# A change to a kernel

A Trainium2 kernel in Tile. Each change is traced through the code before it is run; then its result is given, and at the end why.

## The inputs

From the reference program:

~~~python
D_MODEL = 1024
BATCH = 1
SEQ = 256
DEPTH = 2
N_EVEN = (DEPTH + 1) // 2
N_ODD = DEPTH // 2
POOL_WINDOWS = (2, 4, 8, 16)
POOL_GROUPS = len(POOL_WINDOWS)
POOL_GROUP_DIM = D_MODEL // POOL_GROUPS
SSM_EXPAND = 2
SSM_D_INNER = SSM_EXPAND * D_MODEL
SSM_HEAD_DIM = 64
SSM_N_HEADS = SSM_D_INNER // SSM_HEAD_DIM
SSM_N_GROUPS = 8
SSM_HEADS_PER_GROUP = SSM_N_HEADS // SSM_N_GROUPS
SSM_D_STATE = 128
SSM_CONV = 4
SSM_CHUNK = 128
SSM_BC_DIM = SSM_N_GROUPS * SSM_D_STATE
SSM_CONV_DIM = SSM_D_INNER + 2 * SSM_BC_DIM
SSM_IN_DIM = SSM_D_INNER + SSM_CONV_DIM + SSM_N_HEADS
D_FF_DENSE = 2816
N_EXPERTS = 8
TOP_K = 2
D_FF_EXPERT = 3584
NORM_EPS = 1e-6
SSM_NORM_EPS = 1e-5
DT_MIN = 1e-3
DT_MAX = 1e-1
kernel_name = "hybrid_pool_ssd_moe_trunk"
_drawn_inputs = setup_inputs
def setup_inputs(seed: int = 0) -> dict:
    key = jax.random.key(seed)
    ks = jax.random.split(key, 32)
    f32 = jnp.float32
    def nrm(k, shape, fan_in):
        return jax.random.normal(k, shape, f32) * (fan_in ** -0.5)
    def gain(k, shape):
        return 1.0 + 0.1 * jax.random.normal(k, shape, f32)
    dt0 = jnp.exp(jax.random.uniform(ks[14], (N_ODD, SSM_N_HEADS), f32)
                  * (np.log(DT_MAX) - np.log(DT_MIN)) + np.log(DT_MIN))
    dt_bias = dt0 + jnp.log(-jnp.expm1(-dt0))
    return {
        "x": jax.random.normal(ks[0], (BATCH, SEQ, D_MODEL), f32),
        "pool_norm_w": gain(ks[1], (N_EVEN, D_MODEL)),
        "pool_w": nrm(ks[2], (N_EVEN, POOL_GROUPS, POOL_GROUP_DIM, POOL_GROUP_DIM), POOL_GROUP_DIM),
        "pool_scale": 0.5 + 0.05 * jax.random.normal(ks[3], (N_EVEN, D_MODEL), f32),
        "dense_norm_w": gain(ks[4], (N_EVEN, D_MODEL)),
        "dense_w_gate": nrm(ks[5], (N_EVEN, D_MODEL, D_FF_DENSE), D_MODEL),
        "dense_w_up": nrm(ks[6], (N_EVEN, D_MODEL, D_FF_DENSE), D_MODEL),
        "dense_w_down": nrm(ks[7], (N_EVEN, D_FF_DENSE, D_MODEL), D_FF_DENSE),
        "ssd_norm_w": gain(ks[8], (N_ODD, D_MODEL)),
        "ssd_w_in": nrm(ks[9], (N_ODD, D_MODEL, SSM_IN_DIM), D_MODEL),
        "ssd_conv_w": 0.5 * jax.random.normal(ks[10], (N_ODD, SSM_CONV, SSM_CONV_DIM), f32),
        "ssd_conv_b": 0.02 * jax.random.normal(ks[11], (N_ODD, SSM_CONV_DIM), f32),
        "ssd_dt_bias": dt_bias,
        "ssd_a_log": jnp.log(jax.random.uniform(ks[12], (N_ODD, SSM_N_HEADS), f32, 1.0, 16.0)),
        "ssd_d": gain(ks[13], (N_ODD, SSM_N_HEADS)),
        "ssd_gate_norm_w": gain(ks[15], (N_ODD, SSM_D_INNER)),
        "ssd_w_out": nrm(ks[16], (N_ODD, SSM_D_INNER, D_MODEL), SSM_D_INNER),
        "moe_norm_w": gain(ks[17], (N_ODD, D_MODEL)),
        "moe_w_router": nrm(ks[18], (N_ODD, D_MODEL, N_EXPERTS), D_MODEL),
        "moe_w_gate": nrm(ks[19], (N_ODD, N_EXPERTS, D_MODEL, D_FF_EXPERT), D_MODEL),
        "moe_w_up": nrm(ks[20], (N_ODD, N_EXPERTS, D_MODEL, D_FF_EXPERT), D_MODEL),
        "moe_w_down": nrm(ks[21], (N_ODD, N_EXPERTS, D_FF_EXPERT, D_MODEL), D_FF_EXPERT),
        "final_norm_w": gain(ks[22], (D_MODEL,)),
    }
def setup_inputs(seed=0):
    import zlib
    import numpy as np
    out = dict(_drawn_inputs(seed))
    spreads = {}
    factors = {}
    for name, (base, spread) in spreads.items():
        noise = np.random.default_rng([zlib.crc32(name.encode()), seed]).standard_normal(out[name].shape)
        drawn = base * np.exp(spread * noise) if base else spread * noise
        out[name] = __import__('jax').numpy.asarray(drawn.astype(out[name].dtype))
    for name, factor in factors.items():
        out[name] = (out[name] * factor).astype(out[name].dtype)
    return out
~~~

## The kernel

This version passes the check below. Parts that the changes do not touch are left out, as marked.

~~~python
from contextlib import ExitStack
import concourse.bass as bass
import concourse.tile as tile
from concourse import mybir
from concourse._compat import with_exitstack
F32 = mybir.dt.float32
F32R = mybir.dt.float32r
BF16 = mybir.dt.bfloat16
I32 = mybir.dt.int32
AF = mybir.ActivationFunctionType
ALU = mybir.AluOpType
AX = mybir.AxisListType
P = 128
D = 1024
T = 256
WINDOWS = (2, 4, 8, 16)
NFD = 11
NPAIR = 4
NE = 8
NFB = 7
NEG = -1e30
C_PN, C_GN, C_CB, C_CW, C_DTB, C_AL, C_MN, C_RT = 0, 8, 24, 56, 184, 185, 186, 194
C_ID = 258
C_IOTA, C_INV, C_TRI8 = C_ID + 128, C_ID + 256, C_ID + 320
NCOL = C_ID + 384
B_ID, B_NEG, B_TRI, B_ONE, B_SEL = 0, 128, 256, 384, 512
NBF = 544
NU = 17
NQ = 13
NQA = 15
NU2 = 5
NWARM = 16
class Stream:
    def __init__(self, nc, unit, chunks):
        self.nc, self.chunks = nc, chunks
        self.pools, self.of, self.cur, self.total, self.clock = [], {}, [], 0, 0
        self.add_pool(unit, NU)
        self.nd = self.ns = self.nu = 0
        self.raw, self.parts = {}, {}
        self.used = self.live = self.reserve = 0
        self.look = 2
        self.pool_every = 0
    def add_pool(self, pool, n):
        self.pools.append((pool, [0] * n))
        self.total += n
    def get(self, shape, dt=F32):
# ... lines 47 to 49 left out
        times.pop(0)
        t = pool.tile(shape, dt, tag="u", name="u")
        self.of[id(t)] = (t, times)
        return t
    def put(self, *tiles):
        for t in tiles:
            self.clock += 1
            self.of.pop(id(t))[1].append(self.clock)
            self.used -= 1
    def pump(self, to=1 << 30):
        while self.nd < min(len(self.chunks), to):
            if self.total - self.used <= max(0, self.look + 1 - self.live) + 1 + self.reserve:
                break
            src, scale = self.chunks[self.nd]
            t = self.get([P, src.shape[-1]])
# ... lines 65 to 67 left out
    def ahead(self, to):
        while self.ns < min(to, len(self.chunks)):
            i = self.ns
            src, scale = self.chunks[i]
            n = src.shape[-1]
            if i not in self.raw:
                self.pump(i + 1)
            raw = self.raw.pop(i)
            hi, lo = self.get([P, n], F32R), self.get([P, n], F32R)
            for p, s in enumerate(range(0, n, D)):
                c = slice(s, s + D)
                if scale is None:
                    self.nc.scalar.activation(hi[:, c], raw[:, c], AF.Copy)
                    on_pool = p == 1 and self.pool_every and i % self.pool_every == 0
                    eng = self.nc.gpsimd if on_pool else self.nc.vector
                    eng.tensor_sub(lo[:, c], raw[:, c], hi.bitcast(F32)[:, c])
# ... lines 84 to 93 left out
    def next(self, k, look=None):
        self.ahead(self.nu + 1 + (self.look if look is None else look))
        hi, lo = self.parts.pop(self.nu)
        self.cur.append((hi, lo))
        self.nu += 1
        return (hi.rearrange("p (k f) -> p k f", k=k), lo.rearrange("p (k f) -> p k f", k=k))
    def done(self, n=1):
        for _ in range(n):
            self.put(*self.cur.pop(0))
        self.live -= n
        self.pump()
@with_exitstack
def trunk_kernel(ctx, tc, x, cols, bands, cbf, rows, dskip, poolw, dgate, dup, ddown, wdt, wxbc, wz, wout,
                 mgate, mup, mdown, out, stop=None):
    nc = tc.nc
    cst = ctx.enter_context(tc.tile_pool(name="cst", bufs=1))
    unit = ctx.enter_context(tc.tile_pool(name="unit", bufs=NU))
    qp = ctx.enter_context(tc.tile_pool(name="qp", bufs=NQ))
    sm = ctx.enter_context(tc.tile_pool(name="sm", bufs=1))
    psA = ctx.enter_context(tc.tile_pool(name="psA", bufs=4, space=bass.MemoryType.PSUM))
    psB = ctx.enter_context(tc.tile_pool(name="psB", bufs=4, space=bass.MemoryType.PSUM))
    ctx.enter_context(tc.manual_schedule())
    mm, act, dve, pool = nc.tensor.matmul, nc.scalar.activation, nc.vector, nc.gpsimd
    def pa(shape=(P, 512), dt=F32):
        return psA.tile(list(shape), dt, tag="a", name="a")
    def pb(shape=(P, 512), dt=F32):
        return psB.tile(list(shape), dt, tag="b", name="b")
    def q(shape=(P, 512), dt=F32):
        return qp.tile(list(shape), dt, tag="q", name="q")
    small_n = [0]
    def small(shape, dt=F32, bufs=1):
        small_n[0] += 1
        return sm.tile(list(shape), dt, name=f"s{small_n[0]}")
    xs = cst.tile([P, 2, D], F32, name="xs")
    col = cst.tile([P, NCOL], F32, name="col")
    cb = cst.tile([P, NBF], BF16, name="cb")
    rowp = ctx.enter_context(tc.tile_pool(name="rowp", bufs=1))
    def row(i, eng=None, pool=None):
        t = (pool or rowp).tile([P, D], F32, tag="row", name="row")
        (eng or nc.scalar).dma_start(t, bass.AP(tensor=rows.tensor, offset=rows.offset + i * D,
                                                ap=[[0, P], [1, D]]))
        return t
    core_scope = ctx.enter_context(ExitStack())
    padp = core_scope.enter_context(tc.tile_pool(name="padp", bufs=1))
    qap = core_scope.enter_context(tc.tile_pool(name="qap", bufs=NQA))
    def qa(shape=(P, 512), dt=F32):
        return qap.tile(list(shape), dt, tag="qa", name="qa")
    xv = x.rearrange("(t p) d -> p t d", p=P)
    for t in range(2):
        nc.sync.dma_start(xs[:, t], xv[:, t])
    dsk = cst.tile([P, 32], F32, name="dsk")
    chunks = [(poolw, None)]
    order = []
    for f in range(NFD):
        order += [dgate[f], dup[f]]
        if f:
            order.append(ddown[f - 1])
    order.append(ddown[NFD - 1])
# ... lines 152 to 154 left out
    chunks += [(a, None) for a in order]
    for o in range(8):
        chunks.append((wout[o], [col[:, C_GN + 2 * o + e:C_GN + 2 * o + e + 1] for e in range(2)]))
    nbs = NE * NFB
    def gu(src, b):
        return [(src[b // NFB, b % NFB, h], None) for h in range(2)]
    chunks += gu(mgate, 0) + gu(mup, 0)
    for b in range(nbs):
# ... lines 163 to 168 stand in the diff
    iota1 = col[:, C_IOTA:C_IOTA + P]
    eps6 = cst.tile([P, 1], F32, name="eps6")
    eps5 = cst.tile([P, 1], F32, name="eps5")
    dve.memset(eps6, 1e-6)
    dve.memset(eps5, 1e-5)
    def table(f):
        act(small([P, 1]), eps6, f)
    def mean_square(src, junk, parts, h, on_act=True):
        c = slice(h * 512, (h + 1) * 512)
        if on_act:
            act(junk[:, c], src[:, c], AF.Square, accum_out=parts[:, h:h + 1])
        else:
            dve.scalar_tensor_tensor(junk[:, c], src[:, c], 1.0, src[:, c], op0=ALU.mult, op1=ALU.mult,
                                     accum_out=parts[:, h:h + 1])
    def rstd(parts):
        s1, rs = small([P, 1]), small([P, 1])
        dve.tensor_add(s1, parts[:, 0:1], parts[:, 1:2])
        act(s1, s1, AF.Sqrt, scale=1.0 / D, bias=eps6)
        dve.reciprocal(rs, s1)
        return rs
    def hilo(hi, lo, src):
        act(hi, src, AF.Copy)
        dve.tensor_sub(lo, src, hi.bitcast(F32))
    def norm(t, w, junk, add):
        parts = small([P, 2])
        for h in range(2):
            add(t, h)
            mean_square(xs[:, t], junk, parts, h)
        rs = rstd(parts)
        for h in range(2):
            c = slice(h * 512, (h + 1) * 512)
            dve.scalar_tensor_tensor(junk[:, c], xs[:, t, c], rs, w[:, c], op0=ALU.mult, op1=ALU.mult)
    def norm_T(t, junk, th, tl):
        for kk in range(2):
            ps = pb((P, 4, P))
            for k in range(4):
                nc.tensor.transpose(ps[:, k], junk[:, (4 * kk + k) * P:(4 * kk + k + 1) * P], ident)
            d = (slice(None), slice(4 * kk, 4 * kk + 4), slice(t * P, (t + 1) * P))
            hilo(th[d], tl[d], ps)
    def wst(ps, wh, wl, f, xh, xl, ks):
        n = len(ks)
        for i, k in enumerate(ks):
            c = slice(f * P, (f + 1) * P)
# ... lines 212 to 214 left out
    def rows_mm(acc, lh, ll, wh, wl, start, stop):
        for h in range(2):
            c = slice(h * 512, (h + 1) * 512)
            mm(acc[h], lh, wh[:, c], start=start, stop=False)
            mm(acc[h], lh, wl[:, c], start=False, stop=False)
        for h in range(2):
            c = slice(h * 512, (h + 1) * 512)
            mm(acc[h], ll, wh[:, c], start=False, stop=stop)
# ... lines 223 to 225 left out
    st.look, st.pool_every = 4, 1
# ... lines 227 to 237 left out
    hh, hl = U([P, 2, D], F32R), U([P, 2, D], F32R)
# ... lines 239 to 255 left out
    act(s1, s1, AF.Sqrt, scale=1.0 / D, bias=eps6)
# ... lines 257 to 287 left out
    acc = [[pa(), pa()] for t in range(2)]
# ... lines 289 to 297 left out
    def add_pool(t, h):
        s = slice(h * 512, (h + 1) * 512)
        y = q()
        dve.tensor_mul(y, acc[t][h], w_scale[:, s])
        dve.tensor_add(xs[:, t, s], xs[:, t, s], y)
# ... lines 303 to 319 left out
        ps = pb((P, 2, 256))
# ... lines 321 to 343 left out
    acc = [[pa(), pa()] for t in range(2)]
    def down(f, parts, w=None, ts=(0, 1)):
        dh, dl = w or st.next(2)
# ... lines 347 to 354 left out
    st.look, st.pool_every = 2, 0
    for f in range(NFD):
# ... lines 357 to 360 left out
        hh, hl = q((P, 2, T), F32R), q((P, 2, T), F32R)
# ... lines 362 to 388 left out
    st.reserve = 2
    last = [st.next(2, 2), st.next(2, 2)]
    for i in range(2):
        down(NFD - 2 + i, parts[NFD - 2 + i], last[i], (0,))
    if stop == "dense":
        for i in range(2):
            down(NFD - 2 + i, parts[NFD - 2 + i], last[i], (1,))
# ... lines 396 to 398 left out
        return finish(xs)
    norm(0, w_ssd, xn[:, 0], add_acc)
    down(NFD - 2, parts[NFD - 2], last[0], (1,))
    norm_T(0, xn[:, 0], thz, tlz)
    down(NFD - 1, parts[NFD - 1], last[1], (1,))
    st.done(2)
    norm(1, w_ssd, xn[:, 1], add_acc)
    st.reserve, st.look = 2, 2
    th, tl = thz, tlz
    nega = cst.tile([P, 1], F32, name="nega")
    nc.scalar.dma_start(dsk, bass.AP(tensor=dskip.tensor, offset=dskip.offset, ap=[[0, P], [1, 32]]))
    acs3 = padp.tile([96, T], BF16, name="acs3")
    tmaj = padp.tile([P, 2, P], F32, name="tmaj")
    def dt_part():
        wh, wl = st.next(8)
        dps = pb((P, T))
        wst(dps, wh, wl, 0, th, tl, range(8))
        st.done()
        act(nega, col[:, C_AL:C_AL + 1], AF.Exp)
        pool.tensor_scalar(nega, nega, -1.0, None, op0=ALU.mult)
        v, e, r, s, s2, pz, relu, acs, stk = [qa((P, T)) for _ in range(9)]
        dve.tensor_scalar(v, dps, col[:, C_DTB:C_DTB + 1], None, op0=ALU.add)
        act(e, v, AF.Abs)
        act(e, e, AF.Exp, scale=-1.0)
        act(relu, v, AF.Relu)
        odd = (17, 15, 13, 11, 9, 7, 5, 3)
        kc = small([P, 8])
        for i, k in enumerate(odd):
            pool.memset(kc[:, i:i + 1], 1.0 / k)
        pool.tensor_scalar(r, e, 2.0, None, op0=ALU.add)
        yield
        dve.reciprocal(r, r)
        pool.tensor_mul(s, e, r)
        pool.tensor_mul(s2, s, s)
        pool.tensor_mul(pz, s2, kc[:, 0:1].to_broadcast([P, T]))
        for i in range(1, 8):
            pool.tensor_add(pz, pz, kc[:, i:i + 1].to_broadcast([P, T]))
            pool.tensor_mul(pz, pz, s2)
        pool.tensor_mul(pz, pz, s)
        pool.tensor_add(pz, pz, s)
        pool.tensor_add(pz, pz, pz)
        dt = v
        pool.tensor_add(dt, pz, relu)
        da, one = e, r
        pool.tensor_mul(da, dt, nega.to_broadcast([P, T]))
        pool.memset(one, 1.0)
        yield
        yield
# ... lines 447 to 452 stand in the diff
        for c in range(2):
            l = slice(c * P, (c + 1) * P)
            act(stk[64:96, l], acs[64:96, l], AF.Exp, scale=-1.0, bias=acs[64:96, c * P + 127:c * P + 128])
# ... lines 456 to 479 stand in the diff
    npad = [0]
    def xbc_chunk(ct0):
        wh, wl = st.next(8)
        ps = pb((P, 2, T))
        for c in range(2):
            wst(ps[:, c], wh, wl, c, th, tl, range(8))
        st.done()
        pad = pads[npad[0] % 2]
        npad[0] += 1
        act(pad[:, :, 4:], ps, AF.Copy)
        r = q((P, 2, T))
        w = [[col[:, C_CW + 4 * (ct0 + c) + k:C_CW + 4 * (ct0 + c) + k + 1] for k in range(4)] for c in range(2)]
        bias = [col[:, C_CB + ct0 + c:C_CB + ct0 + c + 1] for c in range(2)]
        act(r[:, 0], ps[:, 0], AF.Identity, scale=w[0][3], bias=bias[0])
        dve.tensor_scalar(r[:, 1], pad[:, 1, 4:], w[1][3], bias[1], op0=ALU.mult, op1=ALU.add)
        for k in range(3):
            for c in range(2):
                dve.scalar_tensor_tensor(r[:, c], pad[:, c, 1 + k:1 + k + T], w[c][k], r[:, c],
                                         op0=ALU.mult, op1=ALU.add)
        return r
    def z_tile(zps, t, i, wh, wl):
        l = slice(t * P, (t + 1) * P)
        for k in range(4):
            a, b = th[:, 4 * i + k, l], tl[:, 4 * i + k, l]
            mm(zps[t], a, wh[:, k], start=i == 0 and k == 0, stop=False)
            mm(zps[t], a, wl[:, k], start=False, stop=False)
            mm(zps[t], b, wh[:, k], start=False, stop=i == 1 and k == 3)
# ... lines 507 to 544 stand in the diff
                for h in range(4):
                    s = B_SEL + 4 * g + h
                    mm(ps[:, h], cb[:96, s:s + 1].to_broadcast([96, P]), acs3[:, c * P:(c + 1) * P],
                       start=False, stop=h == 3)
                w = qa((P, 4, P))
                for h in range(4):
                    act(w[:, h], ps[:, h], AF.Exp, bias=tmaj[:, c, 32 + 4 * g + h:33 + 4 * g + h])
                dve.tensor_mul(w, w, cbp[:, i, c, None, :].to_broadcast([P, 4, P]))
                W[i, c] = w
# ... lines 554 to 595 stand in the diff
    def step(n=1):
        while runs and n:
            try:
                next(runs[0])
            except StopIteration:
                runs.pop(0)
                n += 1
            n -= 1
    for j in range(NPAIR):
        zps = [pb(), pb()]
        if j == 0:
            zw = [st.next(4, 1), st.next(4, 0)]
# ... lines 608 to 610 left out
            free(xn)
# ... lines 612 to 614 left out
            st.done(2)
            dtg = dt_part()
            next(dtg)
        else:
            for i in range(2):
                wh, wl = st.next(4)
                for t in range(2):
                    z_tile(zps, t, i, wh, wl)
                st.done()
                if j == 1:
                    next(dtg, None) if i == 0 else step()
                    st.pool_every = 2
                else:
                    step()
        B = xbc_chunk(16 + 2 * j)
        if j < 2:
            next(dtg, None)
        step()
        C = xbc_chunk(24 + 2 * j)
        sz = [q(), q()]
        for t in range(2):
            act(sz[t], zps[t], AF.Silu)
        act(B, B, AF.Silu)
        act(C, C, AF.Silu)
        step()
        X = []
        for i in range(2):
            X.append(xbc_chunk(4 * j + 2 * i))
            act(X[i], X[i], AF.Silu)
            if j == 0:
                next(dtg, None)
            step()
        runs.append(core(j, B, C, X, sz))
    free(th, tl)
    rtw = col[:, C_RT:C_RT + 64].rearrange("p (k e) -> p k e", k=8)
    pool.tensor_mul(rtw, rtw, col[:, C_MN:C_MN + 8, None].to_broadcast([P, 8, 8]))
    lg = small([P, 2, 8])
    def add_out(t, h):
        s = slice(h * 512, (h + 1) * 512)
        dve.scalar_tensor_tensor(xs[:, t, s], acc[t][h], rgr[:, t:t + 1], xs[:, t, s], op0=ALU.mult, op1=ALU.add)
    def route_x(t, h):
        s = slice(h * 512, (h + 1) * 512)
        xw = q()
        pool.tensor_mul(xw, xs[:, t, s], w_moe[:, s])
        act(hnh[:, t, s], xw, AF.Copy)
        return lambda: dve.tensor_sub(hnl[:, t, s], xw, hnh.bitcast(F32)[:, t, s])
    def route_T(t):
        xT = [q((P, 4, P)), q((P, 4, P))]
        for kk in range(2):
            ps = pa((P, 4, P))
            for k in range(4):
                nc.tensor.transpose(ps[:, k], xs[:, t, (4 * kk + k) * P:(4 * kk + k + 1) * P], ident)
            (act(xT[kk], ps, AF.Copy) if kk else dve.tensor_copy(xT[kk], ps))
        return xT
    def route_l(t, xT):
        lps = pa((P, 8))
        for k in range(8):
            mm(lps, xT[k // 4][:, k % 4], rtw[:, k], start=k == 0, stop=k == 7)
        return lps
    def out_proj(o, w=None, ts=(0, 1)):
        wh, wl = w or st.next(2)
        yh, yl = yT[o // 4]
        for t in ts:
            l = slice(t * P, (t + 1) * P)
            for e in range(2):
                k = (2 * o + e) % 8
# ... lines 681 to 687 stand in the diff
        step(2 if o == 0 else 1)
        if o == 3:
            free(*yT[0])
    step(9)
    core_scope.close()
    st.add_pool(ctx.enter_context(tc.tile_pool(name="unit2", bufs=NU2)), NU2)
    table(AF.Sqrt)
    rg, rgr = small([P, 2]), small([P, 2])
    dve.tensor_reduce(rg, ssq, axis=AX.X, op=ALU.add)
    act(rg, rg, AF.Sqrt, scale=1.0 / 2048, bias=eps5)
    dve.reciprocal(rgr, rg)
    last = [st.next(2, 2), st.next(2, 1)]
    hnh, hnl = U([P, 2, D], F32R), U([P, 2, D], F32R)
    for i in range(2):
        out_proj(6 + i, last[i], (0,))
    sq2 = [small([P, 2]) for t in range(2)]
    junk = [q(), q()]
    for h in range(2):
        add_out(0, h)
        act(junk[0], xs[:, 0, h * 512:(h + 1) * 512], AF.Square, accum_out=sq2[0][:, h:h + 1])
    out_proj(6, last[0], (1,))
    xT = route_T(0)
    lps0 = route_l(0, xT)
    out_proj(7, last[1], (1,))
# ... lines 712 to 714 left out
    for h in range(2):
        add_out(1, h)
        act(junk[1], xs[:, 1, h * 512:(h + 1) * 512], AF.Square, accum_out=sq2[1][:, h:h + 1])
    free(*yT[1])
    st.done(2)
    st.look = 2
    if stop == "ssd":
        return finish(xs)
# ... lines 723 to 725 left out
    wps = pb()
# ... lines 727 to 729 left out
    cgt, ceq = small([P, 2, 8, 8]), small([P, 2, 8, 8])
    other = lg[:, :, None, :].to_broadcast([P, 2, 8, 8])
    own = lg[:, :, :, None].to_broadcast([P, 2, 8, 8])
# ... lines 733 to 735 left out
    dve.tensor_mul(ceq, ceq, tri8[:, None].to_broadcast([P, 2, 8, 8]))
    dve.tensor_add(cgt, cgt, ceq)
    rank = small([P, 2, 8])
    dve.tensor_reduce(rank, cgt, axis=AX.X, op=ALU.add)
    sel = selb = small([P, 2, 8], BF16)
    dve.tensor_scalar(selb, rank, 1.5, None, op0=ALU.is_lt)
    pps = pb((P, 2, 8))
# ... lines 743 to 746 left out
    cps = pb((P, 8))
    mm(cps, ones, selb[:, 0], start=True, stop=False)
    mm(cps, ones, selb[:, 1], start=False, stop=True)
    pos1 = cst.tile([P, 2, 8], F32, name="pos1")
    low[0]()
    dve.tensor_mul(pos1, pps, sel)
    comb = cst.tile([P, 2, 8, 2], F32, name="comb")
    flag = cst.tile([P, 1], I32, name="flag")
    def combine():
        rs2 = [rstd(sq2[t]) for t in range(2)]
        table(AF.Exp)
        top, den, ex = small([P, 2]), small([P, 2]), small([P, 2, 8])
        for t in range(2):
            dve.tensor_scalar(lg[:, t], lg[:, t], rs2[t], None, op0=ALU.mult)
            pool.tensor_copy(comb[:, t, :, 1], rs2[t].to_broadcast([P, 8]))
        dve.tensor_reduce(top, lg, axis=AX.X, op=ALU.max)
        dve.tensor_sub(ex, lg, top[:, :, None].to_broadcast([P, 2, 8]))
        act(ex, ex, AF.Exp)
        dve.tensor_mul(ex, ex, sel)
        dve.tensor_reduce(den, ex, axis=AX.X, op=ALU.add)
        dve.reciprocal(den, den)
        dve.tensor_mul(comb[:, :, :, 0], ex, den[:, :, None].to_broadcast([P, 2, 8]))
        cmx = small([P, 1])
        dve.tensor_reduce(cmx, cps, axis=AX.X, op=ALU.max)
        dve.tensor_scalar(flag, cmx, 128.5, None, op0=ALU.is_gt)
    w_fin = row(4)
    class Pair:
        pass
    def gather(e0, pos):
        pr = Pair()
        pr.D = q((P, 2, 2, P), F32R)
        dve.tensor_tensor(pr.D, iota1[:, None, None, :].to_broadcast([P, 2, 2, P]),
                          pos[:, :, e0:e0 + 2, None].to_broadcast([P, 2, 2, P]), op=ALU.is_equal)
        pr.h, pr.l = U([P, 8, T], F32R), U([P, 8, T], F32R)
        Dv = pr.D.rearrange("p t e s -> p t (e s)")
        if e0 == 0 and pos is pos1:
            low[1]()
            combine()
        yield pr
        for kk in range(4):
            ph, pl = pa((P, 2, T)), pb((P, 2, T))
            for src, ps in ((hnh, ph), (hnl, pl)):
                for k in range(2):
                    c = slice((2 * kk + k) * P, (2 * kk + k + 1) * P)
                    for t in range(2):
                        mm(ps[:, k], src[:, t, c], Dv[:, t], start=t == 0, stop=t == 1)
            act(pr.h[:, 2 * kk:2 * kk + 2], ph, AF.Copy)
            dve.tensor_copy(pr.l[:, 2 * kk:2 * kk + 2], pl)
            yield pr
        ps = pb((P, 2, 2))
        for e in range(2):
            for t in range(2):
                mm(ps[:, e], pr.D.bitcast(F32)[:, t, e], comb[:, t, e0 + e], start=t == 0, stop=t == 1)
        pr.g = small([P, 2, 2])
        dve.tensor_copy(pr.g, ps)
        yield pr
    def transposed_slots(pr, e):
        ps = pb((P, 2, P))
        for t in range(2):
            nc.tensor.transpose(ps[:, t], pr.D.bitcast(F32)[:, t, e], ident)
# ... lines 807 to 820 stand in the diff
            act(yh[h], acc[h], AF.Copy, scale=g)
            dve.scalar_tensor_tensor(yl[h], acc[h], g, yh[h].bitcast(F32), op0=ALU.mult, op1=ALU.subtract)
        return yh, yl
    def gmm(ps, pr, e):
        s = slice(e * P, (e + 1) * P)
        for i in range(2):
            wh, wl = st.next(4)
            for k in range(4):
                a, b = pr.h[:, 4 * i + k, s], pr.l[:, 4 * i + k, s]
                mm(ps, a, wh[:, k], start=i == 0 and k == 0, stop=False)
                mm(ps, a, wl[:, k], start=False, stop=False)
                mm(ps, b, wh[:, k], start=False, stop=i == 1 and k == 3)
            st.done()
    pair = {}
    pr = None
    gen = gather(0, pos1)
    for _ in range(5):
        pair[0] = next(gen)
    def G(b):
        ps = pa()
        gmm(ps, pair[b // NFB // 2], b // NFB % 2)
        return ps
    def Gs(b, ps):
        e = b // NFB
        sil = q()
        act(sil, ps, AF.Silu, scale=pair[e // 2].g[:, e % 2, 1:2])
        if b == nbs - 1:
            table(AF.Sqrt)
        return sil
    def Uk(b, sil):
        e = b // NFB
        ps = pa()
        gmm(ps, pair[e // 2], e % 2)
        dve.scalar_tensor_tensor(sil, ps, pair[e // 2].g[:, e % 2, 1:2], sil, op0=ALU.mult, op1=ALU.mult)
        return sil
    def Tr(h):
        ps = pb((P, 4, P))
        for k in range(4):
            nc.tensor.transpose(ps[:, k], h[:, k * P:(k + 1) * P], ident)
# ... lines 860 to 865 stand in the diff
    h = Uk(0, Gs(0, gps))
    pend = hnext = None
    gen = None
    acc = None
    for b in range(nbs):
        e, fb = b // NFB, b % NFB
        if e % 2 == 1 and e + 1 < NE:
            st.reserve = 2 if fb <= NFB - 4 else 0
        if b + 1 < nbs:
            sil = Gs(b + 1, G(b + 1))
        hh, hl = hnext or Tr(h)
        hnext = None
        if pend is not None:
            scatter(*pend)
            pend = None
        if e % 2 == 1 and fb == NFB - 4 and e + 1 < NE:
            gen = gather(e + 1, pos1)
        if gen is not None:
            if fb == NFB - 2:
                for pair[e // 2 + 1] in gen:
                    pass
                gen = None
            else:
                pair[e // 2 + 1] = next(gen)
        if b + 1 < nbs:
            h = Uk(b + 1, sil)
            if (b + 1) % (2 * NFB) == 2 * NFB - 1:
# ... lines 893 to 911 stand in the diff
    with tc.If(more > 0):
        pos2 = small([P, 2, 8])
# ... lines 914 to 923 stand in the diff
                    ps = pa()
                    for i in range(2):
                        w = U([P, 4, 512])
# ... lines 927 to 937 stand in the diff
                for k in range(4):
                    nc.tensor.transpose(ps[:, k], h[:, k * P:(k + 1) * P], ident)
                hT = q((P, 4, P))
                act(hT, ps, AF.Copy)
                for i in range(2):
                    w = U([P, 2, D])
                    nc.sync.dma_start(w.rearrange("p k f -> p (k f)"), mdown[e, fb, i])
# ... lines 945 to 972 stand in the diff
def layout(np, inputs):
    f32 = np.float32
    a = {k: np.asarray(v) for k, v in inputs.items()}
    r = {}
    r["x"] = a["x"].reshape(T, D)
    inv = np.ones((4, 16), f32)
    band = np.zeros((P, 4, 272), f32)
    tt = np.arange(P)[:, None]
    for g, w in enumerate(WINDOWS):
        to = np.arange(T)[None, :]
# ... lines 983 to 986 left out
        m = ((tt <= tt.T) & (tt > tt.T - w)).astype(f32) - np.where(tt == tt.T, w, 0)
# ... lines 988 to 990 left out
    ident = np.eye(P, dtype=f32)
# ... lines 992 to 994 left out
    r["cols"] = np.concatenate([
# ... lines 996 to 1000 left out
        ident, iota1, np.broadcast_to(inv.reshape(1, 64), (P, 64)), tri8], axis=1)
    bf = mybir.dt.np(BF16) if hasattr(mybir.dt, "np") else None
    if bf is None:
# ... lines 1004 to 1009 left out
    r["cbf"] = np.concatenate([ident, negm, tri, np.ones((P, P), f32), sel], axis=1).astype(bf)
    r["rows"] = np.concatenate([a[k].reshape(1, D) for k in
# ... lines 1012 to 1016 left out
    def kd(w, n):
        return w.reshape(n, 2, P, D).transpose(0, 2, 1, 3).reshape(n, P, 2048)
# ... lines 1019 to 1021 left out
    w_in = a["ssd_w_in"].reshape(D, 6176)
# ... lines 1023 to 1033 left out
def kernel(**inputs):
# ... lines 1035 to 1040 left out
    for name in _INS:
        v = np.ascontiguousarray(arrays[name])
        feed[f"in_{name}"] = v
        args.append(nc.dram_tensor(f"in_{name}", v.shape, mybir.dt.from_np(v.dtype), kind="ExternalInput").ap())
    args.append(nc.dram_tensor("out_0", (T, D), F32, kind="ExternalOutput").ap())
# ... lines 1046 to 1049 left out
~~~

## The check

Each version is built for the chip and then run in the instruction-level simulator with its race detector on. The run must end, and the outputs must be finite and agree with the reference within bounds. A version can fail by a data race, a semaphore race, a deadlock, NaN or inf, wrong values, a read of memory that it has not written, or a refusal by the build. The simulator fills memory that was never written with NaN and refuses most reads of bytes that still belong to an earlier tile. Tile gives a tile its slot at its first write; tiles of one tag take their slots in the order in which the code first writes them, while other ready work may be reordered; a deadlock over slots is found when the kernel is built.

## Change 1, to the kernel above

~~~diff
--- before.py
+++ after.py
@@ -163,6 +163,7 @@
         if b + 1 < nbs:
             chunks += gu(mgate, b + 1) + gu(mup, b + 1)
         chunks += gu(mdown, b)
+    chunks.append(chunks.pop(-3))
     st = Stream(nc, unit, chunks)
     U, free = st.get, st.put
     ident = col[:, C_ID:C_ID + P]
@@ -447,6 +448,14 @@
         for c in range(2):
             l = slice(c * P, (c + 1) * P)
             dve.tensor_tensor_scan(acs[:, l], one[:, l], da[:, l], 0.0, ALU.mult, ALU.add)
+        a1, a2 = qa((P, T), BF16), qa((P, T), BF16)
+        dve.tensor_copy(a1, acs)
+        pool.tensor_sub(s, acs, a1)
+        dve.tensor_copy(acs3[0:32], a1[0:32])
+        dve.tensor_copy(a2, s)
+        pool.tensor_sub(s2, s, a2)
+        dve.tensor_copy(acs3[32:64], a2[32:64])
+        dve.tensor_copy(acs3[64:96], s2[64:96])
         yield
         dve.tensor_copy(stk[0:32], dt[0:32])
         dve.tensor_scalar(stk[32:64], acs[32:64], -1.0, None, op0=ALU.mult)
@@ -456,24 +465,14 @@
         dve.tensor_mul(stk[64:96], stk[64:96], dt[64:96])
         act(stk[96:128], acs[96:128], AF.Exp)
         yield
-        a1, a2 = qa((P, T), BF16), qa((P, T), BF16)
-        dve.tensor_copy(a1, acs)
-        pool.tensor_sub(s, acs, a1)
-        dve.tensor_copy(acs3[0:32], a1[0:32])
-        dve.tensor_copy(a2, s)
-        pool.tensor_sub(s2, s, a2)
-        dve.tensor_copy(acs3[32:64], a2[32:64])
-        dve.tensor_copy(acs3[64:96], s2[64:96])
         ps = pa((P, 2, P))
         for c in range(2):
             nc.tensor.transpose(ps[:, c], stk[:, c * P:(c + 1) * P], ident)
         act(tmaj, ps, AF.Copy)
         yield
-    def hb(what, c, g):
-        o = what * 32 + 4 * g
-        if c is None:
-            return tmaj[:, :, o:o + 4, None].to_broadcast([P, 2, 4, 64])
-        return tmaj[:, c, o:o + 4, None].to_broadcast([P, 4, 64])
+    def hb(what, c, j):
+        o = what * 32 + 8 * j
+        return tmaj[:, c, o:o + 8, None].to_broadcast([P, 8, 64])
     pads = [padp.tile([P, 2, T + 4], F32, name=f"pad{i}") for i in range(2)]
     for p_ in pads:
         pool.memset(p_[:, :, 0:4], 0.0)
@@ -507,38 +506,38 @@
     yT = {}
     ssq = cst.tile([P, 2, NPAIR], F32, name="ssq")
     def core(j, B, C, X, sz):
-        gs = (2 * j, 2 * j + 1)
-        xdt, xd, xde, xts = [], [], [], []
         bps = pa((P, 2, P))
         for i in range(2):
             nc.tensor.transpose(bps[:, i], B[:, i, 0:P], ident)
         bt = qa((P, 2, P))
         act(bt, bps, AF.Copy)
-        for i, g in enumerate(gs):
+        xt = []
+        for c in range(2):
             ps = pa((P, 2, 2, P))
-            for c in range(2):
+            for i in range(2):
                 for s in range(2):
-                    nc.tensor.transpose(ps[:, c, s], X[i][:, s, c * P:(c + 1) * P], ident)
-            xt = qa((P, 2, 4, 64))
-            act(xt.rearrange("p c h d -> p (c h d)"), ps.rearrange("p c s d -> p (c s d)"), AF.Copy)
-            xts.append(xt)
+                    nc.tensor.transpose(ps[:, i, s], X[i][:, s, c * P:(c + 1) * P], ident)
+            xt.append(qa((P, 8, 64)))
+            act(xt[c].rearrange("p h d -> p (h d)"), ps.rearrange("p i s d -> p (i s d)"), AF.Copy)
         cbp = pa((P, 2, 2, P))
         for i in range(2):
             for c in range(2):
                 l = slice(c * P, (c + 1) * P)
                 mm(cbp[:, i, c], B[:, i, l], C[:, i, l], start=True, stop=True)
         yield
-        for xt, g in zip(xts, gs):
-            a, b, e = qa((P, 2, 4, 64)), qa((P, 2, 4, 64)), qa((P, 4, 64))
-            pool.tensor_mul(a, xt, hb(0, None, g))
-            pool.tensor_mul(e, xt[:, 0], hb(2, 0, g))
-            pool.tensor_mul(b, xt, dsk[:, None, 4 * g:4 * g + 4, None].to_broadcast([P, 2, 4, 64]))
-            xdt.append(a)
-            xd.append(b)
-            xde.append(e)
+        xdt, xd = [], []
+        for c in range(2):
+            xdt.append(qa((P, 8, 64)))
+            pool.tensor_mul(xdt[c], xt[c], hb(0, c, j))
+        xde = qa((P, 8, 64))
+        pool.tensor_mul(xde, xt[0], hb(2, 0, j))
+        for c in range(2):
+            xd.append(qa((P, 8, 64)))
+            pool.tensor_mul(xd[c], xt[c], dsk[:, 8 * j:8 * j + 8, None].to_broadcast([P, 8, 64]))
         W = {}
         for c in range(2):
-            for i, g in enumerate(gs):
+            for i in range(2):
+                g = 2 * j + i
                 ps = pa((P, 4, P))
                 mm(ps, cb[:, B_ID:B_ID + P], cb[:, None, B_NEG:B_NEG + P].to_broadcast([P, 4, P]),
                    start=True, stop=False)
@@ -554,42 +553,39 @@
             yield
         sps = pa((P, 2, 256))
         for i in range(2):
-            mm(sps[:, i], bt[:, i], xde[i].rearrange("p h d -> p (h d)"), start=True, stop=True)
+            mm(sps[:, i], bt[:, i], xde[:, 4 * i:4 * i + 4].rearrange("p h d -> p (h d)"), start=True, stop=True)
         S = qa((P, 2, 256))
         act(S, sps, AF.Copy)
-        y = [None, None]
-        yps = pa((P, 2, 4, 64))
+        def diag(c):
+            yps = pa((P, 8, 64))
+            for h in range(8):
+                mm(yps[:, h], W[h // 4, c][:, h % 4], xdt[c][:, h], start=True, stop=True)
+            return yps
+        def gated(c, eng):
+            yf = xd[c].rearrange("p h d -> p (h d)")
+            eng.tensor_mul(yf, yf, sz[c])
+            act(sz[c], yf, AF.Square, accum_out=ssq[:, c, j:j + 1])
+        yps = diag(0)
+        dve.tensor_add(xd[0], xd[0], yps)
+        gated(0, pool)
+        yield
+        ops = pa((P, 8, 64))
         for i in range(2):
-            for h in range(4):
-                mm(yps[:, i, h], W[i, 0][:, h], xdt[i][:, 0, h], start=True, stop=True)
-        y[0] = qa((P, 2, 4, 64))
-        for i in range(2):
-            dve.tensor_add(y[0][:, i], xd[i][:, 0], yps[:, i])
-        yield
-        ops = pa((P, 2, 4, 64))
-        for i in range(2):
-            mm(ops[:, i].rearrange("p h d -> p (h d)"), C[:, i, P:], S[:, i], start=True, stop=True)
-        y[1] = qa((P, 2, 4, 64))
-        for i, g in enumerate(gs):
-            dve.tensor_mul(y[1][:, i], ops[:, i], hb(3, 1, g))
-        yps = pa((P, 2, 4, 64))
-        for i in range(2):
-            for h in range(4):
-                mm(yps[:, i, h], W[i, 1][:, h], xdt[i][:, 1, h], start=True, stop=True)
-        for i in range(2):
-            pool.tensor_add(y[1][:, i], y[1][:, i], xd[i][:, 1])
-            dve.tensor_add(y[1][:, i], y[1][:, i], yps[:, i])
+            mm(ops[:, 4 * i:4 * i + 4].rearrange("p h d -> p (h d)"), C[:, i, P:], S[:, i], start=True, stop=True)
+        yo = qa((P, 8, 64))
+        dve.tensor_mul(yo, ops, hb(3, 1, j))
+        pool.tensor_add(xd[1], xd[1], yo)
+        yps = diag(1)
+        dve.tensor_add(xd[1], xd[1], yps)
+        gated(1, dve)
         yield
         if j % 2 == 0:
             yT[j // 2] = (U([P, 8, T], F32R), U([P, 8, T], F32R))
         yh, yl = yT[j // 2]
         for t in range(2):
-            yf = y[t].rearrange("p i h d -> p (i h d)")
-            pool.tensor_mul(yf, yf, sz[t])
-            act(sz[t], yf, AF.Square, accum_out=ssq[:, t, j:j + 1])
             ps = pa((P, 4, P))
             for k in range(4):
-                nc.tensor.transpose(ps[:, k], yf[:, k * P:(k + 1) * P], ident)
+                nc.tensor.transpose(ps[:, k], xd[t].rearrange("p h d -> p (h d)")[:, k * P:(k + 1) * P], ident)
             d = (slice(None), slice(4 * (j % 2), 4 * (j % 2) + 4), slice(t * P, (t + 1) * P))
             hilo(yh[d], yl[d], ps)
     runs = []
@@ -681,7 +677,7 @@
                 rows_mm(acc[t], yh[:, k, l], yl[:, k, l], wh[:, e], wl[:, e], o == 0 and e == 0, o == 7 and e == 1)
         if w is None:
             st.done()
-    st.reserve, st.look, st.pool_every = 2, 3, 3
+    st.reserve, st.look, st.pool_every = 2, 2, 3
     acc = [[pb(), pb()] for t in range(2)]
     for o in range(6):
         out_proj(o)
@@ -807,14 +803,16 @@
         dt = q((P, 2, P), F32R)
         act(dt, ps, AF.Copy)
         return dt
+    def scatter_part(dt, yh, yl, t, h):
+        ps = pa() if h else pb()
+        mm(ps, dt[:, t], yh[h], start=True, stop=False)
+        mm(ps, dt[:, t], yl[h], start=False, stop=True)
+        s = slice(h * 512, (h + 1) * 512)
+        dve.tensor_add(xs[:, t, s], xs[:, t, s], ps)
     def scatter(dt, yh, yl):
         for t in range(2):
             for h in range(2):
-                ps = pa() if h else pb()
-                mm(ps, dt[:, t], yh[h], start=True, stop=False)
-                mm(ps, dt[:, t], yl[h], start=False, stop=True)
-                s = slice(h * 512, (h + 1) * 512)
-                dve.tensor_add(xs[:, t, s], xs[:, t, s], ps)
+                scatter_part(dt, yh, yl, t, h)
     def gate_out(acc, g):
         yh, yl = [q(dt=F32R), q(dt=F32R)], [q(dt=F32R), q(dt=F32R)]
         for h in range(2):
@@ -860,6 +858,14 @@
         hh, hl = q((P, 4, P), F32R), q((P, 4, P), F32R)
         hilo(hh, hl, ps)
         return hh, hl
+    def D_half(b, i, acc, hh, hl):
+        dh, dl = st.next(2)
+        last = (b, i) == (nbs - 2, 1)
+        for k in range(2):
+            kk = 2 * i + k
+            rows_mm(acc, hh[:, kk], hl[:, kk], dh[:, k], dl[:, k], b % NFB == 0 and kk == 0,
+                    last and k == 1 if b >= nbs - 2 else b % NFB == NFB - 1 and kk == 3)
+        st.done()
     st.reserve = 0
     gps = G(0)
     next(gen)
@@ -893,19 +899,19 @@
                 free(pair[e // 2].h, pair[e // 2].l)
         if fb == 0:
             acc = [pb(), pb()]
+        pr = pair[e // 2]
+        if fb == NFB - 1:
+            dt = transposed_slots(pr, e % 2)
         for i in range(2):
             if b == nbs - 2 and i == 1:
-                hnext = Tr(h)
-            dh, dl = st.next(2)
-            for k in range(2):
-                kk = 2 * i + k
-                rows_mm(acc, hh[:, kk], hl[:, kk], dh[:, k], dl[:, k], fb == 0 and kk == 0, fb == NFB - 1 and kk == 3)
-            st.done()
-        if fb == NFB - 1:
-            pr = pair[e // 2]
-            dt = transposed_slots(pr, e % 2)
+                break
+            D_half(b, i, acc, hh, hl)
+        if b == nbs - 2:
+            held = (b, 1, acc, hh, hl)
+            hnext = Tr(h)
+        if fb == NFB - 1 and b < nbs - 1:
             pend = (dt,) + gate_out(acc, pr.g[:, e % 2, 0:1])
-    scatter(*pend)
+    D_half(*held)
     assert st.nu == len(chunks)
     more = nc.values_load(flag[0:1, 0:1], min_val=0, max_val=1,
                           skip_runtime_bounds_check_because="a comparison's result")
@@ -914,10 +920,10 @@
         dve.tensor_scalar(pos2, pos1, -128.0, None, op0=ALU.add)
         for e in range(NE):
             if e % 2 == 0:
-                for pr in gather(e, pos2):
+                for pr2 in gather(e, pos2):
                     pass
             s = slice((e % 2) * P, (e % 2) * P + P)
-            acc = [pb(), pb()]
+            acc2 = [pa(), pa()]
             for fb in range(NFB):
                 pss = []
                 for src in (mgate, mup):
@@ -927,11 +933,11 @@
                         nc.sync.dma_start(w.rearrange("p k f -> p (k f)"), src[e, fb, i])
                         for k in range(4):
                             kk = 4 * i + k
-                            mm(ps, pr.h.bitcast(F32)[:, kk, s], w[:, k], start=kk == 0, stop=False)
-                            mm(ps, pr.l.bitcast(F32)[:, kk, s], w[:, k], start=False, stop=kk == 7)
+                            mm(ps, pr2.h.bitcast(F32)[:, kk, s], w[:, k], start=kk == 0, stop=False)
+                            mm(ps, pr2.l.bitcast(F32)[:, kk, s], w[:, k], start=False, stop=kk == 7)
                         free(w)
                     pss.append(ps)
-                h, g = q(), pr.g[:, e % 2, 1:2]
+                h, g = q(), pr2.g[:, e % 2, 1:2]
                 act(h, pss[0], AF.Silu, scale=g)
                 dve.scalar_tensor_tensor(h, pss[1], g, h, op0=ALU.mult, op1=ALU.mult)
                 ps = pb((P, 4, P))
@@ -945,28 +951,33 @@
                     for k in range(2):
                         kk = 2 * i + k
                         for hf in range(2):
-                            mm(acc[hf], hT[:, kk], w[:, k, hf * 512:(hf + 1) * 512],
+                            mm(acc2[hf], hT[:, kk], w[:, k, hf * 512:(hf + 1) * 512],
                                start=fb == 0 and kk == 0, stop=fb == NFB - 1 and kk == 3)
                     free(w)
-            dt = transposed_slots(pr, e % 2)
-            scatter(dt, *gate_out(acc, pr.g[:, e % 2, 0:1]))
+            dt2 = transposed_slots(pr2, e % 2)
+            scatter(dt2, *gate_out(acc2, pr2.g[:, e % 2, 0:1]))
             if e % 2:
-                free(pr.h, pr.l)
+                free(pr2.h, pr2.l)
+    table(AF.Sqrt)
     ov = out.rearrange("(t p) d -> p t d", p=P)
     o = U([P, 2, D])
     jk = U([P, 2, D])
-    sq, sd, rs = [[small([P, 1]) for t in range(2)] for _ in range(3)]
-    table(AF.Sqrt)
-    dve.scalar_tensor_tensor(jk[:, 0], xs[:, 0], 1.0, xs[:, 0], op0=ALU.mult, op1=ALU.mult, accum_out=sq[0])
-    pool.tensor_mul(o[:, 1], xs[:, 1], w_fin)
-    act(jk[:, 1], xs[:, 1], AF.Square, accum_out=sq[1])
+    sq = [small([P, 2]) for t in range(2)]
+    yh, yl = gate_out(acc, pr.g[:, 1, 0:1])
     for t in range(2):
-        act(sd[t], sq[t], AF.Sqrt, scale=1.0 / D, bias=eps6)
-        dve.reciprocal(rs[t], sd[t])
-        if t == 0:
-            dve.scalar_tensor_tensor(o[:, 0], xs[:, 0], rs[0], w_fin, op0=ALU.mult, op1=ALU.mult)
-        else:
-            act(o[:, 1], o[:, 1], AF.Copy, scale=rs[1])
+        for h in range(2):
+            scatter_part(dt, yh, yl, t, h)
+            mean_square(xs[:, t], jk[:, t], sq[t], h)
+        if t:
+            pool.tensor_mul(o[:, 1], xs[:, 1], w_fin)
+    for t in range(2):
+        rs = rstd(sq[t])
+        for h in range(2):
+            s = slice(h * 512, (h + 1) * 512)
+            if t == 0:
+                dve.scalar_tensor_tensor(o[:, 0, s], xs[:, 0, s], rs, w_fin[:, s], op0=ALU.mult, op1=ALU.mult)
+            else:
+                act(o[:, 1, s], o[:, 1, s], AF.Copy, scale=rs)
         nc.sync.dma_start(ov[:, t], o[:, t])
 def _columns(v, n):
     return v.reshape(n, P).T
~~~

### Trace

1. Hunks in order.
- a. `chunks.append(chunks.pop(-3))` reorders the last weight chunks.
- b. The `acs3` split moves ahead of a `yield`; tag `qa`. `hb` now covers 8 heads per pair `j`.
- c. `core` is rebuilt per chunk `c`: `xt`, `xdt`, `xd`, `xde`, `yo` in `qa`; psA tiles; gating moves into `gated`.
- d. `st.look` goes from 3 to 2 for the out projection.
- e. `scatter_part` is split out of `scatter`.
- f. `D_half` is added, with new start and stop flags.
- The main loop holds back half 1 of block `nbs-2`; `dt` is made earlier; the last `scatter` moves behind `tc.If`, so `acc` (tag `b`), `dt` (tag `q`) and `pr` live across `tc.If`.
- h. Inside the `If`: renames, and `acc2 = [pa(), pa()]` in place of psB.
- i. The tail does `gate_out`, `scatter_part`, `mean_square`, `rstd`.

2. Hunk a against f and g. nbs = 56. The list ends d54h0, d54h1, d55h0, d55h1, since b = 55 adds no gate or up chunks. Index -3 is d54h1, so the tail becomes d54h0, d55h0, d55h1, d54h1. Consumption: b = 54 takes gate55 (2), up55 (2), `D_half(54,0)`, then breaks. b = 55 takes two halves. `D_half(*held)` takes the last. The orders match.

3. Flags in `D_half`. b = 49 has fb = 0 and gives start at kk = 0. For b = 54 and 55 stop is `last and k == 1`, true only in the held call, which is issued last. `held` keeps the `hh, hl` of b = 54, and `hnext = Tr(h)` takes h of block 55, because `Uk(b + 1, sil)` ran earlier in that trip. The sum covers all 28 k-pieces once.

4. Tag `q` (13 slots) in the main loop. Trip 54 allocates sil55, hh54, hl54, hh55, hl55; trip 55 adds `dt`. At an ordinary expert end: sil, hh, hl, dt, then yh and yl (4). That stays under 13. The earlier `dt` reads `pr.D`, written by `gather` long before. Its psB tile sits beside `acc` (2) and the `Tr` tile: 4 of 4, and both short tiles are freed by readers already issued.

5. Hunk b. `s` and `s2` are overwritten after `pool.tensor_add(pz, pz, s)`, which precedes the block in program order. `acs` is written by the scan just above. `a1`, `a2` bring `dt_part` to 11 `qa` tiles of 15, and they are now taken before any `core` step. `acs3` is written earlier than before. `tmaj` keeps its segment. Counting `next(dtg)`: at j = 0 one after creation, one after B, two after X; at j = 1 the call at i = 0 runs the exp segment, the call after B runs the `tmaj` segment, and the `step()` at i = 1 runs only core's first segment, which has no `hb`. The second segment follows the `tmaj` write.

6. Tag `qa` in `core`. Allocation order: bt, xt0, xt1, xdt0, xdt1, xde, xd0, xd1 (8), four W (12), S (13), yo (14). The old code took 18. While j = 0 overlaps `dt_part`, only bt, xt0, xt1 are taken before the `tmaj` segment: 11 + 3 = 14 ≤ 15. Cores run one after another through `runs[0]`. No wait on a later instruction arises.

7. Indices in `core`. `xt[c]` holds head 4i + 2s + half, so local head h belongs to group i = h // 4. `hb` offset `what*32 + 8j` covers the old 4g ranges for g = 2j, 2j+1. `W[h // 4, c][:, h % 4]` pairs with `xdt[c][:, h]`. `xde[:, 4i:4i+4]` matches `bt[:, i]`. Chunk 1 adds `yo`, then `yps`, then gates. Each psA tile is at most 512 fp32, one bank. `pool` touches only SBUF tiles; each `dve` op has at most one PSUM input. The eight matmuls in `diag` each carry start and stop on disjoint columns; the Trainium skill, page "PSUM — Partial Sum Buffer", states that a first matmul clears bits and leaves data, so earlier columns survive.

8. Tag `a` in `core`: `cbp` lives until the last W product; the other tiles have readers issued at once. Four slots suffice. Hunk d only lowers look-ahead.

9. Inside the `If`, tag `b` (4 slots). Outer `acc` holds 2 until the tail. `gather` takes `pl` one at a time, the transpose `ps` one, `scatter_part` one. Two free slots suffice. `cps` is last read in `combine`, long before.

10. Inside the `If`, tag `a` (4 slots). The lines before `ps = pa()` are printed: `for fb`, `pss = []`, `for src in (mgate, mup)`, so each fb takes two psA tiles. Slots are given at first write.
- fb = 0: gate `ps` takes slot 1, up `ps` slot 2. `act(h, pss[0], ...)` and the `scalar_tensor_tensor` read them. `acc2[0]`, `acc2[1]` are first written afterwards and take slots 3 and 4.
- fb = 1 to 6: the two `pss` tiles reuse the slots freed by the previous reads; total 4.
- End of expert: `gate_out(acc2, ...)` reads `acc2` before `scatter_part` asks for `pa()` at h = 1.
- Next pair: `ph` tiles come one at a time.
Is creation order at odds with write order? `acc2` is created before `pss` but written after. The rule is that tiles of a tag are first written in code write order, and the peak in that order is exactly 4. No cycle follows.

11. Inside the `If`, tag `q`. Outer `dt` holds 1; outer `pr.D` is last read before the `If`. Inside: `pr2.D` 1, h and hT 2, dt2 1, yh and yl 4. That is 9 of 13. `pr.g` is a `small` tile with its own name, written outside. The renames keep `pr`, `dt`, `acc` pointing at the outer tiles, all written before the `If`, whether or not the branch runs. Holding tiles across the block is new for tags `b` and `q`; `hnh` and `xs` show that tiles do cross it. How the builder counts slots across the block is not printed.

12. Tail. `pr.g[:, 1, 0:1]` is expert 7's gate (7 % 2 = 1). `gate_out` reads `acc` after the stop matmul. `scatter_part(t, h)` writes `xs[:, t, s]`, then `mean_square` reads that half and writes `parts[:, h]`, so both columns of `sq[t]` are written before `rstd`. `pool.tensor_mul(o[:, 1], ...)` follows both halves of t = 1. psB at h = 0 needs one slot of two or more free. `o[:, 0]` is written in both halves before its DMA. The order of additions into `xs` changes only rounding. `small` takes as many tiny tiles as before.

13. Weighing. No printed line yields a fault. Chunk order, flags and head indices agree. The riskiest new access is `acc2` in psA with zero spare slots; `act(h, pss[0], ...)` and the following `scalar_tensor_tensor` free both `pss` slots without waiting on `acc2`. Second is `acc` held across `tc.If`, covered by moving `acc2` out of psB. The forecast is a pass, with a slot deadlock at build as the residual risk.

Verdict before the run: it passes the check (chance of passing: 70 in 100).

### Result

The version deadlocked.

~~~text
DeadlockException: Deadlock detected!
Tile q_12496 (needed by I-12493, BassTileConditionalBlock from kernel.py::918) is waiting for a slot of tag 'q' (without tag= or offset=, a tile's tag is its name) of pool 'qp' (bufs=13); only 1 of that tag's slots is held (by q_12442), but this control-flow block can't start until as many are free as its body uses.
If the tiles on a line above must be live at the same time, raise bufs= for their tag or give some of them another tag.
  line 1057, in kernel: with tile.TileContext(nc) as tc:
~~~

## Trying a fix

The message says that the block from line 918, `tc.If(more > 0)`, cannot start because too few `qp` slots are free, although `q_12442` holds only 1 of 13. So the body is charged all 13, whereas step 11 counted 9 live tiles. The held tile is likely the outer `dt`: `transposed_slots` writes it before the block, and the tail's `scatter_part` reads it afterwards. Moving the last scatter behind the block set this off. The block waits for a slot whose release comes after it. A repair must finish that read before the block. Tag `b` has the same slip: `acc` holds 2 of 4 slots across a body that also uses `pb`. Scattering before the block releases both; moving `dt` to another tag would leave `acc` held.

~~~diff
--- before.py
+++ after.py
@@ -913,4 +913,5 @@
             pend = (dt,) + gate_out(acc, pr.g[:, e % 2, 0:1])
     D_half(*held)
+    scatter(dt, *gate_out(acc, pr.g[:, 1, 0:1]))
     assert st.nu == len(chunks)
     more = nc.values_load(flag[0:1, 0:1], min_val=0, max_val=1,
@@ -964,8 +965,6 @@
     jk = U([P, 2, D])
     sq = [small([P, 2]) for t in range(2)]
-    yh, yl = gate_out(acc, pr.g[:, 1, 0:1])
     for t in range(2):
         for h in range(2):
-            scatter_part(dt, yh, yl, t, h)
             mean_square(xs[:, t], jk[:, t], sq[t], h)
         if t:
~~~

The last readers of `dt` and `acc` now stand before the block, so neither `q` nor `b` is held across it by the last expert. Before the block, `dt`, four output tiles and at most four `hh`/`hl` tiles make nine of 13. `acc` leaves two `b` slots for the scatter. The norm still reads `xs` after any overflow addition. The remaining risk is `acc2` filling tag `a`, or a fault hidden by the failed build. Chance of passing: 85 in 100.

The patched version passed the check.

The run confirms that reading `dt` and `acc` before the block removes the deadlock; the patched version was not run on a chip. The patch cures the fault for the check and keeps `D_half`, the early `dt` and the tail's norm by halves. It gives up the interleaving of the last scatter with the tail's norm. The message names tag `q` alone. That `b` has the same slip follows from the message's rule, since the body calls `pb()` far more than four times while `acc` holds two slots, but no run tested `acc` alone. "A repair must finish that read before the block" is too strict: the message itself offers another tag, and by its rule a tag for `dt` that the body does not use would also lift the wait for `q`.

## Why change 1 failed

The rule comes from the message: as it puts it, this control-flow block can't start until as many slots of the tag are free as its body uses, so here a small live peak does not admit it. The body calls `q()` 8 × (14 + 1 + 4) + 4 = 156 times. In the earlier kernel `scatter(*pend)` ran before the `If` and released the last expert's tiles. In change 1 `dt` is the one `q` tile in the printed code that is written before the block and read after it.

On a chip. The build stops while the instructions are being ordered, so no program exists and nothing reaches a chip.

The trace in hindsight. Step 11 reached the place and closed it wrongly: "That is 9 of 13." The sum is a bound on the tiles live together, but the step assumed that the block is admitted on that figure while conceding "How the builder counts slots across the block is not printed." The printed code showed the risk: many `q()` calls in the body's loops, and the removal of `scatter(*pend)`, which had been the last reader of `dt` before the `If`.

The precedent "`hnh` and `xs` show that tiles do cross it" was weak. `xs` has its own name in `cst`, and the pool behind `hnh` is chosen in lines left out.

Step 9's "Two free slots suffice" and step 13's "covered by moving `acc2` out of psB" rest on the same assumption; the body still calls `pb()`. The patched version no longer holds `acc` there. Step 13 ranked `acc2` first, which the patched version keeps in psA. Its "No printed line yields a fault" was false: the printed tail reads `dt`, a `q` tile, after a block whose body calls `q()`. Step 6's "The old code took 18" recounts to 16.

To carry over. When a tile is written before a control-flow block, not used in its body and still read after it, check whether the body allocates from that tile's tag: by the message here, the block starts only when as many slots of the tag are free as its body uses. A body that allocates many more tiles than the tag has slots was refused here with one slot held outside, although its live peak fitted.
